# A change to a kernel

A Trainium2 kernel in raw Bass. Each change is traced through the code before it is run; then its result is given, and at the end why.

## The inputs

From the reference program:

~~~python
D_MODEL = 1024
BATCH = 1
SEQ = 512
DEPTH = 2
DEC_BATCH = 8
DEC_SEQ = 8
PAST_LEN = 4096
PAGE_SIZE = 128
N_AB = (DEPTH + 1) // 2
N_C = DEPTH // 2
D_A = D_MODEL // 2
POOL_WINDOWS = (2, 4, 8, 16)
N_POOL_GROUPS = len(POOL_WINDOWS)
POOL_GROUP = D_A // N_POOL_GROUPS
POOL_BUF = max(POOL_WINDOWS) - 1
D_B = D_MODEL // 2
CONV_K = 31
CONV_BUF = CONV_K - 1
D_C = D_MODEL
H_C = 8
CHUNK = 128
D_FF = 2816
FFN_K = 3
FFN_BUF = FFN_K - 1
EPS = 1e-6
kernel_name = "pool_conv_sgu_hybrid_step"
_drawn_inputs = setup_inputs
def setup_inputs(seed: int = 0) -> dict:
    key = jax.random.key(seed)
    ks = jax.random.split(key, 32)
    f32 = jnp.float32
    def nrm(k, shape, scale):
        return jax.random.normal(k, shape, f32) * scale
    return {
        "x_prompt": nrm(ks[0], (BATCH, SEQ, D_MODEL), 1.0),
        "x_sample": nrm(ks[1], (DEC_BATCH, DEC_SEQ, D_MODEL), 1.0),
        "state_pool": nrm(ks[2], (N_AB, DEC_BATCH, POOL_BUF, D_A), 1.0),
        "state_conv": nrm(ks[3], (N_AB, DEC_BATCH, CONV_BUF, D_B), 0.5),
        "state_ffn": nrm(ks[4], (DEPTH, DEC_BATCH, FFN_BUF, 2 * D_FF), 1.0),
        "mix_norm": 1.0 + nrm(ks[5], (DEPTH, D_MODEL), 0.02),
        "w_in_ab": nrm(ks[6], (N_AB, D_MODEL, D_A + 2 * D_B), D_MODEL ** -0.5),
        "pool_w": nrm(ks[7], (N_AB, N_POOL_GROUPS, POOL_GROUP, POOL_GROUP), POOL_GROUP ** -0.5),
        "pool_scale": 0.5 + nrm(ks[8], (N_AB, D_A), 0.05),
        "conv_w": nrm(ks[9], (N_AB, CONV_K, D_B), CONV_K ** -0.5),
        "conv_b": nrm(ks[10], (N_AB, D_B), 0.02),
        "conv_norm_g": 1.0 + nrm(ks[11], (N_AB, D_B), 0.02),
        "conv_norm_b": nrm(ks[12], (N_AB, D_B), 0.02),
        "w_out_ab": nrm(ks[13], (N_AB, D_A + D_B, D_MODEL), (D_A + D_B) ** -0.5),
        "w_in_c": nrm(ks[14], (N_C, D_MODEL, 2 * D_C), D_MODEL ** -0.5),
        "sgu_norm_g": 1.0 + nrm(ks[15], (N_C, D_C), 0.02),
        "sgu_norm_b": nrm(ks[16], (N_C, D_C), 0.02),
        "sgu_w": nrm(ks[17], (N_C, H_C, CHUNK, CHUNK), 0.5 * CHUNK ** -0.5),
        "sgu_bias": 1.0 + nrm(ks[18], (N_C, H_C, CHUNK), 0.1),
        "w_out_c": nrm(ks[19], (N_C, D_C, D_MODEL), D_C ** -0.5),
        "ffn_norm": 1.0 + nrm(ks[20], (DEPTH, D_MODEL), 0.02),
        "w_up": nrm(ks[21], (DEPTH, D_MODEL, 2 * D_FF), D_MODEL ** -0.5),
        "ffn_conv_w": nrm(ks[22], (DEPTH, FFN_K, 2 * D_FF), FFN_K ** -0.5),
        "ffn_conv_b": nrm(ks[23], (DEPTH, 2 * D_FF), 0.02),
        "w_down": nrm(ks[24], (DEPTH, D_FF, D_MODEL), D_FF ** -0.5),
        "final_norm": 1.0 + nrm(ks[25], (D_MODEL,), 0.02),
    }
def setup_inputs(seed=0):
    import zlib
    import numpy as np
    out = dict(_drawn_inputs(seed))
    spreads = {}
    factors = {'conv_b': 3.019,
     'conv_norm_g': 5.11,
     'conv_norm_b': 6.106,
     'sgu_norm_g': 23.207,
     'sgu_norm_b': 23.243,
     'ffn_conv_b': 3.2,
     'final_norm': 22.058,
     'pool_scale': 4.872,
     'ffn_norm': 2.768,
     'sgu_bias': 3.212}
    for name, (base, spread) in spreads.items():
        noise = np.random.default_rng([zlib.crc32(name.encode()), seed]).standard_normal(out[name].shape)
        drawn = base * np.exp(spread * noise) if base else spread * noise
        out[name] = __import__('jax').numpy.asarray(drawn.astype(out[name].dtype))
    for name, factor in factors.items():
        out[name] = (out[name] * factor).astype(out[name].dtype)
    return out
~~~

## The kernel

This version passes the check below. Parts that the changes do not touch are left out, as marked.

~~~python
from contextlib import ExitStack
import concourse.bass as bass
from concourse import mybir
F32 = mybir.dt.float32
F32R = mybir.dt.float32r
ALU = mybir.AluOpType
ACT = mybir.ActivationFunctionType
P = 128
PSUM_BANK = 512
WINDOWS = (2, 4, 8, 16)
def hybrid_trunk(nc, x, params, w_in_ab, pool_w, w_out_ab, w_in_c, w_out_c, w_up, w_down, gate_w, gate_bias,
                 gate_w_samples, pool_state, conv_state, ffn_state, state_pool, state_conv, y_prompt, y_sample,
                 pool_prompt, pool_old, pool_new, conv_prompt, conv_old, conv_new, sgu_v_prompt, sgu_v_sample,
                 ffn_rows):
    _, PR, D = y_prompt.shape
    NS, DS, _ = y_sample.shape
    SM = NS * DS
    T = PR + SM
    HALF = T // 2
    KD = D // P
    DH = D // 2
    KH = DH // P
    KF = w_down.shape[3] // P
    GROUPS = ((0, 8), (8, 8), (16, KF - 16))
# ... lines 25 to 31 stand in the diff
    CH = PR // P
    EPS = 1e-6
    RT = CH + 1
    U_IN0 = 0
    N_IN0 = 3 * KH
    U_OUT0 = U_IN0 + N_IN0
# ... lines 38 to 42 left out
    U_FFN = (U_FFN0, U_FFN1)
    N_UNITS = U_FFN1 + N_FFN
    U_GROUP = [sum(2 * n + KD for _, n in GROUPS[:g]) for g in range(len(GROUPS))]
    POOL_ORDER = tuple(reversed(range(KH)))
    PAIR_UNIT = (0, 3, 6, 9)
# ... lines 48 to 54 stand in the diff
    def tiles_of(u):
        if U_OUT0 <= u < U_FFN0:
            return KH
        for f in U_FFN:
            for b, (_, n) in zip(U_GROUP, GROUPS):
# ... lines 60 to 67 left out
    for name, n in param_tiles(KD, KH, KF, TAPS, FK):
# ... lines 69 to 72 left out
    GL = CB + PR + NS * (CB + DS)
    XL = PB + PR + NS * (PB + DS)
# ... lines 75 to 78 left out
    with ExitStack() as ctx:
        def sb(name, shape, dt=F32):
            return ctx.enter_context(nc.sbuf_tensor(name, shape, dt))
        def sem(name):
            return ctx.enter_context(nc.semaphore(name))
        ctx.enter_context(nc.allow_non_contiguous_dma(reason="small state rows"))
        X = sb("residual", [P, KD, T])
        xh = sb("x_hi", [P, KD, T], F32R)
        xl = sb("x_lo", [P, KD, T], F32R)
# ... lines 88 to 97 left out
        sq = sb("squares", [P, 2, T])
        sqacc = sb("squares_sum", [P, T])
# ... lines 100 to 106 left out
        arena = sb("arena", [P, ARENA])
# ... lines 108 to 117 left out
        conv_o = cut(0, KH, T)
# ... lines 119 to 126 left out
        glu = cut(XA0 + KH * XL, KH, GL)
# ... lines 128 to 144 left out
        block_w = cut(G0 + 2 * KD * P + T, KD, SM)[0:SM]
        PS = ctx.enter_context(nc.psum_tensor("psum", [P, 8, PSUM_BANK], F32))
        acc = lambda slot: PS[:, 2 * slot:2 * slot + 2, 0:HALF]
        S0, S1, M0, M1 = 4, 5, 6, 7
        halves = lambda v: v.rearrange("p (a t) -> p a t", a=2)
        smp = lambda v, n=DS: v.rearrange("p (s t) -> p s t", t=n)
        ld_x = [sem(f"ld_x{k}") for k in range(KD)]
        ld_p0, ld_par, ld_pw = sem("ld_p0"), sem("ld_par"), sem("ld_pool_w")
        ld_ps, ld_cs, ld_fs = sem("ld_pool_state"), sem("ld_conv_state"), sem("ld_ffn_state")
        ld_gw, ld_gb = sem("ld_gate_w"), sem("ld_gate_b")
        raw_ready = [sem("raw_ready0"), sem("raw_ready1")]
        hi_ready, lo_ready, unit_done, acc_free = sem("w_hi_ready"), sem("w_lo_ready"), sem("unit_done"), sem("acc_free")
        const_ready, ident_ready, corr_ready = sem("const_ready"), sem("ident_ready"), sem("corr_ready")
        states_ready = sem("states_ready")
        xh_ready, xl_ready = sem("xh_ready"), sem("xl_ready")
        sq_ready, sq_added = sem("sq_ready"), sem("sq_added")
        var_mm, std_ready, rinv_ready, diag_ready = sem("var_mm"), sem("std_ready"), sem("rinv_ready"), sem("diag_ready")
        bc_mm, rstd_ready = sem("bc_mm"), sem("rstd_ready")
# ... lines 163 to 168 stand in the diff
        pool_mm, hh_ready, h_lo_ready = sem("pool_mm"), sem("hh_ready"), sem("h_lo_ready")
        ya_read, ya_hi, ya_ready = sem("ya_read"), sem("ya_hi"), sem("ya_ready")
        mean_mm, cent_ready = sem("mean_mm"), sem("cent_ready")
        csq_ready, csq_added = sem("csq_ready"), sem("csq_added")
        cn_ready, cs_ready = sem("cn_ready"), sem("cs_ready")
        st_out = sem("st_out")
        tap0_ready, tap1_ready, tap_ready = sem("tap0_ready"), sem("tap1_ready"), sem("tap_ready")
        silu_ready, h_ready, pad_ready, stash_ready = sem("silu_ready"), sem("h_ready"), sem("pad_ready"), sem("stash_ready")
        st_ffn, gw_ready = sem("st_ffn"), sem("gate_w_ready")
        vsum = sem("vsum")
        vsq_ready, vsq_added = sem("vsq_ready"), sem("vsq_added")
        vn_ready, va_ready, v_T = sem("vn_ready"), sem("va_ready"), sem("v_T")
        vrow_ready, st_v, z_mm, zb_ready = sem("vrow_ready"), [sem("st_v0"), sem("st_v1")], sem("z_mm"), sem("zb_ready")
        uz_ready = sem("uz_ready")
        y_row_done = sem("y_row_done")
        xg_ready, y_T, yrow_ready, y_scaled, st_y = sem("xg_ready"), sem("y_T"), sem("yrow_ready"), sem("y_scaled"), sem("st_y")
        st_state = sem("st_state")
# ... lines 186 to 191 left out
        def _(sp):
            def load(slot, u, src):
                if not isinstance(u, int) or u >= 2:
                    sp.wait_ge(lo_ready, u - 1)
                sp.dma_start(w_raw[slot][:, 0:src.shape[1]], src).then_inc(raw_ready[slot], 16)
# ... lines 197 to 204 left out
            for k in range(KD):
                sp.dma_start(X[:, k, :], x[:, k, :]).then_inc(ld_x[k], 16)
# ... lines 207 to 211 left out
            for u in range(2, N_IN0):
                load(u % 2, U_IN0 + u, w_in_ab[u])
                if u == 3:
                    sp.dma_start(poolw[:, :, :], pool_w).then_inc(ld_pw, 16)
                    sp.dma_start(pool_old[:, :, :], state_pool[0, :, DS:PB, :]).then_inc(st_state, 16)
                    sp.dma_start(conv_old[:, :, :], state_conv[0, :, DS:CB, :]).then_inc(st_state, 16)
# ... lines 218 to 220 left out
            for layer in range(2):
# ... lines 222 to 224 left out
                for (t0, n), ub in zip(GROUPS, U_GROUP):
# ... lines 226 to 228 left out
            for n, r in enumerate((0, 2, CH)):
# ... lines 230 to 232 left out
                else:
                    sp.dma_start(ys_rows, y_rows[P - SM:P, CH, :]).then_inc(st_y, 16)
            sp.wait_ge(st_state, 16 * 2)
            sp.wait_ge(st_out, 16 * 4)
            sp.wait_ge(st_ffn, 16 * 2)
            sp.wait_ge(st_v[0], 16 * KD)
            sp.wait_ge(st_v[1], 16 * KD)
# ... lines 240 to 247 stand in the diff
                                                start=(first and n == 0), stop=(final and n == 2))
                return last
            def weights(u):
                pe.wait_ge(lo_ready, u + 1)
                if not isinstance(u, int) or u >= 2:
                    pe.wait_ge(acc_free, u - 1)
            def unit(q, u, nk, rh, rl, ready=None, base=0, middle=None, r0=0, order=None):
                weights(u)
                order = order or range(nk)
                for at, k in enumerate(order):
                    if ready is not None:
                        pe.wait_ge(ready, base + at + 1)
                    last = products(q, k, r0 + k, nk, rh, rl, at == 0, at == nk - 1)
                    if middle is not None and at == nk // 2:
                        middle()
                last.then_inc(unit_done, 1)
            def two_units(u, nk, rh, rl, ready, base):
                for q in range(2):
                    weights(u + q)
                    for k in range(nk - 1):
                        if q == 0:
                            pe.wait_ge(ready, base + k + 1)
                        products((u + q) % 4, k, k, nk, rh, rl, k == 0, False)
                pe.wait_ge(ready, base + nk)
                for q in range(2):
                    products((u + q) % 4, nk - 1, nk - 1, nk, rh, rl, False, True).then_inc(unit_done, 1)
            def row_sums(src, first=True, final=True, bank=S0, at=0):
                for r in range(RT):
                    lo = r * P if r < CH else T - P
                    last = nc.tensor.matmul(PS[:, bank, at + r:at + r + 1], src[:, lo:lo + P], ones[:, 0:1],
                                            start=(first and r == 0), stop=(final and r == RT - 1),
                                            skip_group_check=True)
                return last
            def spread(r):
                pe.wait_ge(diag_ready, r + 1)
                nc.tensor.matmul(PS[:, M0, 0:PR], ones[:, :], diag[:, 0:CH, :], start=True, stop=True)
                nc.tensor.matmul(PS[:, M1, 0:SM], ones[:, :], diag[:, CH, P - SM:P], start=True, stop=True)\
                    .then_inc(bc_mm, 1)
            def norm_sums(n, r, bank=S0, at=0):
                pe.wait_ge(sq_added, (KD - 1) * (n + 1))
# ... lines 288 to 312 stand in the diff
                if c:
                    pe.wait_ge(conv_whole, c)
                else:
                    pe.wait_ge(acc_free, U_IN0 + 3)
                for n in range(PE_TAPS):
                    k = V_TAPS + n
                    pe.wait_ge(tap_w_ready, PE_TAPS * c + n + 1)
                    last = nc.tensor.matmul(PS[:, S0, 0:PR], tap_w[:, n, :], glu[:, c, k:k + PR],
                                            start=(n == 0), stop=(n == PE_TAPS - 1))
                last.then_inc(conv_mm, 1)
            def pool_map(n, slot, free):
                pe.wait_ge(d_ready, n + 1)
                pe.wait_ge(acc_free, free)
# ... lines 326 to 332 left out
                nc.tensor.matmul(PS[:, 2 * slot, 0:SM], w, d_t[n][:, PR:T], start=True, stop=True).then_inc(pool_mm, 1)
            def conv_mean(c):
                for half in range(2):
                    last = nc.tensor.matmul(PS[:, M0 + half, 0:HALF], ones[:, :],
# ... lines 337 to 339 left out
            def in_units(*us):
                for u in us:
                    unit(u % 4, U_IN0 + u, KD, xh, xl)
# ... lines 343 to 345 left out
            pool_map(0, 0, U_IN0 + 7)
# ... lines 347 to 349 left out
            pool_map(1, 1, U_IN0 + 10)
# ... lines 351 to 353 left out
            pool_map(2, 0, U_IN0 + 11)
            conv_taps(3)
            pool_map(3, 1, U_IN0 + 12)
            pe.wait_ge(ya_read, 6)
            def ya_unit(m, middle=None):
                unit(m % 4, U_OUT0 + m, KH, hh, hl, ya_ready if m == 0 else None, 0, middle, order=POOL_ORDER)
# ... lines 360 to 365 stand in the diff
            ya_unit(1)
            ya_unit(2)
            ya_unit(3)
            pe.wait_ge(csq_added, KH - 1)
# ... lines 370 to 378 left out
            def plain_units(u0, nk, rh, rl, n):
                with pe.Fori(0, n // 4) as i:
                    for q in range(4):
                        unit(q, i * 4 + (u0 + q), nk, rh, rl)
# ... lines 383 to 408 left out
            def out_rows(j, m):
# ... lines 410 to 414 left out
                nc.tensor.transpose(PS[:, M1, 0:P], xg[:, j, T - P:T], ident[:, :]).then_inc(y_T, 1)
# ... lines 416 to 424 left out
            def v_turn(m):
# ... lines 426 to 432 left out
                nc.tensor.transpose(PS[0:SM, M1, 0:P], V[:, m, PR:T], ident[:, :]).then_inc(v_T, 1)
            def gate(m):
# ... lines 435 to 445 left out
            def v_mean():
                pe.wait_ge(vsum, KD - 1)
                for half in range(2):
                    last = nc.tensor.matmul(PS[:, S0 + half, 0:HALF], ones[:, :],
                                            sq[:, 0, half * HALF:(half + 1) * HALF], start=True, stop=True)
                last.then_inc(mean_mm, 1)
            def v_var():
                pe.wait_ge(vsq_added, KD - 1)
                pe.wait_ge(cent_ready, KH + KD)
                row_sums(sqacc).then_inc(var_mm, 1)
# ... lines 456 to 479 left out
            pe.wait_ge(sq_added, (KD - 1) * 4 + KD - 2)
            row_sums(sqacc, final=False)
            pe.wait_ge(sq_ready, KD * 5)
            row_sums(sq[:, 1, :], first=False).then_inc(var_mm, 1)
            out_rows(1, KD - 1)
        @block.scalar
        def _(act):
            act.dma_start(par[:, 0:NP0], params[:, 0:NP0]).then_inc(ld_p0, 16)
            def split(slot, u, pair, nk):
                act.wait_ge(raw_ready[slot % 2], (pair + 1) * 16)
                if not isinstance(u, int) or u >= 4:
                    act.wait_ge(unit_done, u - 3)
                nc.scalar.activation(w_hi[slot][:, 0:nk * P], w_raw[slot % 2][:, 0:nk * P], ACT.Copy).then_inc(hi_ready, 1)
            def split_n(u):
                if u < N_UNITS:
                    split(u % 4, u, u // 2, tiles_of(u))
# ... lines 496 to 498 left out
            def gain_hi(n, m, gname, gi):
                act.wait_ge(*((ld_x[m], 16) if n == 0 else (acc_free, X_FINAL[n] + m + 1)))
                nc.scalar.activation(xh[:, m, :], X[:, m, :], ACT.Identity, bias=0.0,
                                     scale=pcol(gname, gi)).then_inc(xh_ready, 1)
            def square(n, m, r):
                if m == 0:
                    if r:
                        act.wait_ge(var_mm, r)
                        act.wait_ge(bc_mm, r)
                    if n == 1:
# ... lines 509 to 514 stand in the diff
                act.wait_ge(var_mm, r + 1)
                nc.scalar.activation(std[:, :], PS[:, bank, at:at + RT], ACT.Sqrt, bias=eps[:, 0:1],
                                     scale=1.0 / width).then_inc(std_ready, 1)
            def take_rstd(r, dst):
                act.wait_ge(bc_mm, r + 1)
                nc.scalar.activation(dst[:, 0:PR], PS[:, M0, 0:PR], ACT.Copy)
                nc.scalar.activation(dst[:, PR:T], PS[:, M1, 0:SM], ACT.Copy).then_inc(rstd_ready, 1)
            def table_for(n, func):
                nc.scalar.activation(table[:, n:n + 1], eps[:, 0:1], func)
            act.wait_ge(const_ready, 2)
            table_for(0, ACT.Sqrt)
            act.wait_ge(ld_p0, 16)
            for m in range(KD):
                gain_hi(0, m, "mix_norm", m)
# ... lines 529 to 548 stand in the diff
                else:
                    act.wait_ge(ld_par, 16)
                    act.wait_ge(ident_ready, 1)
                for n in range(PE_TAPS):
# ... lines 553 to 559 stand in the diff
                g = POOL_ORDER[n]
                act.wait_ge(acc_free, U_IN0 + POOL_UNIT[n] + 1)
                new = smp(xa[:, g, PB + PR:XL], PB + DS)[:, :, PB:]
                nc.scalar.activation(d_t[n][:, 0:PR], xa[:, g, PB:PB + PR], ACT.Copy, scale=-float(WINDOWS[g]))
                nc.scalar.activation(smp(d_t[n][:, PR:T]), new, ACT.Copy, scale=-float(WINDOWS[g])).then_inc(wx_ready, 1)
                nc.scalar.activation(smp(new_x[:, g, :]), new, ACT.Copy).then_inc(new_packed, 1)
            def pool_hi(n, slot):
                g = POOL_ORDER[n]
                act.wait_ge(pool_mm, n + 1)
                if n == 0:
                    act.wait_ge(pool_scale_ready, 1)
                nc.scalar.activation(d_t[n][:, PR:T], PS[:, 2 * slot, 0:SM], ACT.Identity, bias=0.0,
                                     scale=pcol("pool_scale", g)).then_inc(ya_read, 1)
                nc.scalar.activation(d_t[n][:, 0:PR], PS[:, M0, 0:PR], ACT.Identity, bias=0.0,
# ... lines 574 to 589 stand in the diff
                    diagonals(u // 3 - 1)
                if u == 8:
                    pool_hi(0, 0)
                if u == 11:
                    pool_hi(1, 1)
            diagonals(3)
            window_x(3)
            table_for(1, ACT.Sqrt)
            pool_hi(2, 0)
            split_n(U_OUT0 + 3)
            pool_hi(3, 1)
            for c in range(KH):
                last = nc.scalar.activation(smp(new_glu[:, c, :]), smp(glu[:, c, CB + PR:GL], CB + DS)[:, :, CB:],
                                            ACT.Copy)
            last.then_inc(new_packed, 1)
            def states_out():
                act.wait_ge(new_packed, KH + 1)
                act.wait_ge(acc_free, U_IN0 + N_IN0)
# ... lines 608 to 610 left out
                act.dma_start(conv_prompt, glu[:, :, PR:PR + CB]).then_inc(st_out, 16)
                act.dma_start(conv_new, new_glu).then_inc(st_out, 16)
            def conv_square(c):
# ... lines 614 to 616 left out
                nc.scalar.activation(d_t[c], conv_o[:, c, :], ACT.Square).then_inc(csq_ready, 1)
            def conv_silu(c):
# ... lines 619 to 622 left out
                nc.scalar.activation(hh[:, KH + c, :], conv_o[:, c, :], ACT.Copy).then_inc(hh_ready, 1)
# ... lines 624 to 643 left out
            def ffn(layer):
                n = 2 * layer + 1
                r = (2, 5)[layer]
                for g, ((t0, nt), ub) in enumerate(zip(GROUPS, U_GROUP)):
# ... lines 648 to 656 left out
                    def step(i, ahead, before=None, start=False):
                        for j in range(2):
                            ahead(j)
                            if start and j == 0:
                                root(r, D)
                                take_rstd(r, rstd)
                            if j == 0 and before is not None:
                                product_hi(before)
                            act.wait_ge(acc_free, i * 2 + (u0 + j + 1))
                            act.wait_ge(pad_ready, (i + c0) * 2 + (j + 1))
                            ti = i + (t0 + j * KF)
                            nc.scalar.activation(cv[:, j, :], up[:, j, 0:CL], ACT.Identity,
                                                 bias=pcol("ffn_conv_b", ti + layer * 2 * KF),
                                                 scale=pcol("ffn_conv_w", ti + layer * FK * 2 * KF)).then_inc(tap0_ready, 1)
                            if j == 0:
                                act.wait_ge(tap_ready, (i + c0) * 2 + 1)
                                nc.scalar.activation(cv[:, 0, :], cv[:, 0, :], ACT.Silu).then_inc(silu_ready, 1)
# ... lines 674 to 736 left out
            def v_take(m):
# ... lines 738 to 743 left out
                nc.scalar.activation(v_rows[m % 2][0:SM, CH, :], PS[0:SM, M1, 0:P], ACT.Copy).then_inc(vrow_ready, 1)
                act.wait_ge(vrow_ready, 2 * m + 2)
                act.dma_start(sgu_v_prompt[0, 0, :, m * P:(m + 1) * P], v_rows[m % 2][:, CH - 1, :]).then_inc(st_v[m % 2], 16)
                act.dma_start(sgu_v_sample[0, :, :, m * P:(m + 1) * P].rearrange("s t p -> (s t) p"),
                              v_rows[m % 2][0:SM, CH, :]).then_inc(st_v[m % 2], 16)
# ... lines 749 to 789 left out
        def _(pool):
# ... lines 791 to 800 left out
            def split(slot, u, nk):
                pool.wait_ge(hi_ready, u + 1)
                nc.gpsimd.tensor_tensor(w_lo[slot][:, 0:nk * P], w_raw[slot % 2][:, 0:nk * P],
                                        w_hi[slot][:, 0:nk * P].bitcast(F32), ALU.subtract).then_inc(lo_ready, 1)
# ... lines 805 to 820 stand in the diff
            def windows(n):
                g = POOL_ORDER[n]
                pool.wait_ge(acc_free, U_IN0 + POOL_UNIT[n] + 1)
                if n == 0:
# ... lines 825 to 829 left out
                src, lo, width = xa[:, g, :], 0, 1
                for level in range(g + 1):
                    dst = pool_tmp[level % 2]
                    lo += width
                    nc.gpsimd.tensor_tensor(dst[:, lo:XL], src[:, lo:XL], src[:, lo - width:XL - width], ALU.add)\
# ... lines 835 to 840 left out
                nc.gpsimd.tensor_tensor(src[:, PB:PB + w - 1], src[:, PB:PB + w - 1], corr[:, c0:c0 + w - 1], ALU.mult)\
# ... lines 842 to 845 left out
                nc.gpsimd.tensor_tensor(d_t[n][:, 0:PR], src[:, PB:PB + PR], d_t[n][:, 0:PR], ALU.add)
                nc.gpsimd.tensor_tensor(smp(d_t[n][:, PR:T]), smp(src[:, PB + PR:XL], PB + DS)[:, :, PB:],
                                        smp(d_t[n][:, PR:T]), ALU.add).then_inc(d_ready, 1)
            def pool_lo(n):
                g = POOL_ORDER[n]
# ... lines 851 to 857 stand in the diff
                if u == 9:
                    pool_lo(0)
            windows(3)
            pool_lo(1)
            pool_lo(2)
            split_n(U_OUT0 + 3)
            pool_lo(3)
            for m in range(1, 2 * KD):
                split_n(U_OUT0 + m + 3)
            pool.wait_ge(st_out, 16 * 4)
            pool.wait_ge(xl_ready, 2 * KD)
            nc.gpsimd.memset(up[:, :, 0:FB], 0.0).then_inc(pads_zero, 1)
            def ffn(layer):
                for g, ((t0, nt), ub) in enumerate(zip(GROUPS, U_GROUP)):
# ... lines 872 to 879 left out
                    def step(i, ahead, start=False):
                        for j in range(2):
                            if start and layer == 0 and j == 0:
                                pool.wait_ge(ld_fs, 16)
                            if not (layer == 0 and start):
                                pool.wait_ge(tap_ready, (i + c0) * 2 + (j - 1))
                            pads(j, i)
                            ahead(j)
                            pool.wait_ge(acc_free, i * 2 + (u0 + j + 1))
                            ti = i + (t0 + j * KF)
                            dst = stash[:, :, ti:ti + 1] if isinstance(ti, int) else stash[:, :, bass.ds(ti, 1)]
                            nc.gpsimd.tensor_copy(dst[:, 0:FB, :].rearrange("p r o -> p (r o)"), up[:, j, PR:PR + FB])\
                                .then_inc(stash_ready, 1)
                            nc.gpsimd.tensor_copy(
                                dst[:, FB:, :].rearrange("p (s r) o -> p s (r o)", r=FB),
                                smp(up[:, j, FB + PR:UL], FB + DS)[:, :, DS:DS + FB]).then_inc(stash_ready, 1)
                    first = 0
                    if g == 0:
                        for e in range(2):
                            step(e, lambda j: split_n(u0 + 2 * e + j + 3), start=(e == 0))
                        first = 1
# ... lines 901 to 910 left out
            for m in range(KD):
                split_n(U_IN1 + m + 3)
                if m == 2:
# ... lines 914 to 916 left out
                    nc.gpsimd.affine_select(out=block_w, in_=block_w, compare_op=ALU.is_ge, fill=0.0, base=0,
                                            pattern=[[0, KD], [1, SM]], channel_multiplier=-1).then_inc(gw_ready, 1)
                if m == 1:
                    pool.wait_ge(acc_free, U_IN1 + 2)
                    pool.wait_ge(bc_mm, 4)
                    nc.gpsimd.tensor_tensor(sq[:, 0, :], V[:, 0, :], V[:, 1, :], ALU.add).then_inc(vsum, 1)
                elif m > 1:
                    pool.wait_ge(acc_free, U_IN1 + m + 1)
                    pool.wait_ge(vsum, m - 1)
                    nc.gpsimd.tensor_tensor(sq[:, 0, :], sq[:, 0, :], V[:, m, :], ALU.add).then_inc(vsum, 1)
# ... lines 927 to 929 left out
            pool.wait_ge(xl_ready, 4 * KD)
# ... lines 931 to 935 left out
        def _(dve):
            def x_lo(n, m, gname, gi):
                dve.wait_ge(xh_ready, KD * n + m + 1)
                nc.vector.scalar_tensor_tensor(out=xl[:, m, :], in0=X[:, m, :], scalar=pcol(gname, gi),
                                               in1=xh[:, m, :].bitcast(F32), op0=ALU.mult, op1=ALU.subtract)\
                    .then_inc(xl_ready, 1)
            def add_square(n, m):
                dve.wait_ge(sq_ready, KD * n + m + 1)
                if m > 1:
                    dve.wait_ge(sq_added, (KD - 1) * n + m - 1)
                nc.vector.tensor_tensor(sqacc[:, :], sqacc[:, :], sq[:, m % 2, :], ALU.add).then_inc(sq_added, 1)
            def residual(u, m):
                dve.wait_ge(unit_done, u + 1)
                nc.vector.tensor_tensor(halves(X[:, m, :]), acc(u % 2), halves(X[:, m, :]), ALU.add)\
                    .then_inc(acc_free, 1)
            def factors(r):
# ... lines 952 to 954 left out
                if r < 6:
                    for t in range(RT):
                        last = nc.vector.tensor_scalar(diag[:, t, :], ident[:, :], rinv[:, t:t + 1], None, ALU.mult)
                    last.then_inc(diag_ready, 1)
            def scaled(u, dst):
                dve.wait_ge(unit_done, u + 1)
                nc.vector.tensor_tensor(halves(dst), acc(u % 2), halves(rstd[:, :]), ALU.mult).then_inc(acc_free, 1)
            def scaled_padded(slot, u, dst, pad):
                dve.wait_ge(unit_done, u + 1)
                nc.vector.tensor_tensor(dst[:, pad:pad + HALF], PS[:, 2 * slot, 0:HALF], rstd[:, 0:HALF], ALU.mult)
                nc.vector.tensor_tensor(dst[:, pad + HALF:pad + PR], PS[:, 2 * slot + 1, 0:PR - HALF],
                                        rstd[:, HALF:PR], ALU.mult)
                n = NS * (pad + DS)
# ... lines 968 to 983 stand in the diff
            def make_glu(c):
                if c == 0:
                    dve.wait_ge(pads_zero, 2)
# ... lines 987 to 1065 stand in the diff
            for c in range(KH):
                nc.vector.scalar_tensor_tensor(out=halves(conv_o[:, c, :]), in0=PS[:, M0:M1 + 1, 0:HALF],
                                               scalar=-1.0 / DH, in1=halves(conv_o[:, c, :]), op0=ALU.mult,
                                               op1=ALU.add).then_inc(cent_ready, 1)
            residual(U_OUT0 + 1, 1)
            for c in (0, 2):
                dve.wait_ge(csq_ready, c + 2)
                nc.vector.tensor_tensor(d_t[c], d_t[c], d_t[c + 1], ALU.add).then_inc(csq_added, 1)
            dve.wait_ge(csq_added, 2)
            nc.vector.tensor_tensor(d_t[0], d_t[0], d_t[2], ALU.add).then_inc(csq_added, 1)
# ... lines 1076 to 1080 left out
            def conv_norm(c):
                nc.vector.tensor_tensor(conv_o[:, c, :], conv_o[:, c, :], rstd[:, :], ALU.mult).then_inc(cn_ready, 1)
# ... lines 1083 to 1097 left out
            for m in range(KD):
                dve.wait_ge(acc_free, U_OUT0 + m + 1)
# ... lines 1100 to 1103 left out
            def ffn(layer):
                n = 2 * layer + 1
                r = (2, 5)[layer]
                for g, ((t0, nt), ub) in enumerate(zip(GROUPS, U_GROUP)):
                    u0 = U_FFN[layer] + ub
                    c0 = layer * KF + t0
                    def product_lo(i):
# ... lines 1111 to 1117 left out
                        nc.vector.tensor_tensor(smp(lo_[:, PR:T]), smp(cv[:, 2, PR:PR + NS * (FB + DS)], FB + DS)[:, :, FB:],
                                                smp(hi_[:, PR:T].bitcast(F32)), ALU.subtract).then_inc(h_lo_ready, 1)
                    def step(i, before=None):
                        for j in range(2):
                            u = i * 2 + (u0 + j)
                            if layer or g or not isinstance(i, int) or i > 0:
                                dve.wait_ge(stash_ready, (i + c0) * 4 + (2 * j - 2))
                            scaled_padded(j, u, up[:, j, :], FB)
                            if j == 0 and before is not None:
                                product_lo(before)
                            dve.wait_ge(tap0_ready, (i + c0) * 2 + (j + 1))
                            ti = i + (t0 + j * KF)
                            for k in range(1, FK):
                                if k > 1:
                                    dve.wait_ge(tap1_ready, (i + c0) * 2 + (j + 1))
                                nc.vector.scalar_tensor_tensor(
                                    out=cv[:, j, :], in0=up[:, j, k:k + CL],
                                    scalar=pcol("ffn_conv_w", ti + (layer * FK + k) * 2 * KF), in1=cv[:, j, :],
                                    op0=ALU.mult, op1=ALU.add).then_inc(tap1_ready if k == 1 else tap_ready, 1)
                        dve.wait_ge(silu_ready, i + c0 + 1)
                        dve.wait_ge(tap_ready, (i + c0) * 2 + 2)
                        nc.vector.tensor_tensor(cv[:, 2, :], cv[:, 0, :], cv[:, 1, :], ALU.mult).then_inc(h_ready, 1)
# ... lines 1140 to 1181 left out
            def v_center(m):
                nc.vector.scalar_tensor_tensor(out=halves(V[:, m, :]), in0=PS[:, S0:S1 + 1, 0:HALF],
                                               scalar=-1.0 / D, in1=halves(V[:, m, :]), op0=ALU.mult,
                                               op1=ALU.add).then_inc(cent_ready, 1)
            def add_v_square(m):
# ... lines 1187 to 1189 left out
                nc.vector.tensor_tensor(sqacc[:, :], sqacc[:, :], sq[:, m % 2, :], ALU.add).then_inc(vsq_added, 1)
# ... lines 1191 to 1226 left out
            for n, r in enumerate((0, 2, CH)):
                if r < CH:
                    rows = y_rows[:, r, :]
                    nc.vector.tensor_scalar(rows, rows, rinv[:, r:r + 1], None, ALU.mult).then_inc(y_row_done, 1)
                else:
                    rows = y_rows[P - SM:P, CH, :]
                    nc.vector.tensor_scalar(rows, rows, rinv[P - SM:P, CH:CH + 1], None, ALU.mult).then_inc(y_row_done, 1)
def param_tiles(KD, KH, KF, TAPS, FK):
    return [("mix_norm", 2 * KD), ("ffn_norm", 2 * KD), ("final_norm", KD), ("pool_scale", KH), ("conv_b", KH),
            ("conv_norm_g", KH), ("conv_norm_b", KH), ("sgu_norm_g", KD), ("sgu_norm_b", KD), ("conv_w", TAPS * KH),
            ("ffn_conv_w", 2 * FK * 2 * KF), ("ffn_conv_b", 2 * 2 * KF)]
def kernel(**inputs):
# ... lines 1239 to 1245 left out
    kh = dh // P
    kf = a["w_down"].shape[1] // P
    taps, fk = a["conv_w"].shape[1], a["ffn_conv_w"].shape[1]
    pb, cb, fb = (a["state_pool"].shape[2], taps - 1, fk - 1)
    def columns(w, order):
        k, n = w.shape
# ... lines 1252 to 1258 stand in the diff
    tokens = np.concatenate([a["x_prompt"].reshape(pr, d), a["x_sample"].reshape(ns * ds, d)])
    gw = a["sgu_w"][0]
    samples = np.zeros((ns, ds, kd, ns, ds), np.float32)
    for s in range(ns):
        samples[s, :, :, s, :] = gw[:, :ds, :ds].transpose(2, 0, 1)
    arrays = {
        "x": tokens.reshape(pr + ns * ds, kd, P).transpose(2, 1, 0),
        "params": np.concatenate([a[name].reshape(-1, P) for name, _ in param_tiles(kd, kh, kf, taps, fk)]).T,
# ... lines 1267 to 1275 left out
        "gate_w_samples": samples.reshape(ns * ds, kd, ns * ds),
# ... lines 1277 to 1306 left out
~~~

## The check

Each version is built for the chip and then run in the instruction-level simulator with its race detector on. The run must end, and the outputs must be finite and agree with the reference within bounds. A version can fail by a data race, a semaphore race, a deadlock, NaN or inf, wrong values, a read of memory that it has not written, or a refusal by the build. The simulator fills memory that was never written with NaN and refuses most reads of bytes that still belong to an earlier tile.

## Change 1, to the kernel above

~~~diff
--- before.py
+++ after.py
@@ -25,7 +25,7 @@
     PB = state_pool.shape[2]
     CB = state_conv.shape[2]
     TAPS = CB + 1
-    PE_TAPS = 8
+    PE_TAPS = 10
     V_TAPS = TAPS - PE_TAPS
     FB = ffn_state.shape[3] // NS
     FK = FB + 1
@@ -48,7 +48,7 @@
     POOL_UNIT = (2, 5, 8, 11)
     IN0 = [None] * N_IN0
     for c, u in enumerate(PAIR_UNIT):
-        IN0[u], IN0[u + 1] = KH + c, 2 * KH + c
+        IN0[u], IN0[u + 1] = 2 * KH + c, KH + c
     for g, u in zip(POOL_ORDER, POOL_UNIT):
         IN0[u] = g
     assert KH == 4 and not any(u % 4 for u in (U_OUT0, U_FFN0, U_IN1, U_OUT1, U_FFN1, *U_GROUP))
@@ -163,6 +163,7 @@
         sig_ready, glu_ready = sem("sig_ready"), sem("glu_ready")
         conv_step, pads_zero = sem("conv_step"), sem("pads_zero")
         tap_w_ready, conv_mm, conv_whole = sem("tap_w_ready"), sem("conv_mm"), sem("conv_whole")
+        conv_samples = sem("conv_samples")
         new_packed = sem("new_packed")
         wx_ready, win_step, d_ready = sem("window_x_ready"), sem("win_step"), sem("d_ready")
         pool_scale_ready = sem("pool_scale_ready")
@@ -240,8 +241,10 @@
             sp.wait_ge(st_y, 16 * RT)
         @block.tensor
         def _(pe):
-            def products(q, k, r_at, nk, rh, rl, first, final, slot=None):
+            def products(q, k, r_at, nk, rh, rl, first, final, slot=None, lo=None):
                 for n, (w, r) in enumerate(((w_hi, rh), (w_hi, rl), (w_lo, rh))):
+                    if n == 2 and lo is not None:
+                        pe.wait_ge(lo_ready, lo + 1)
                     for half in range(2):
                         last = nc.tensor.matmul(PS[:, 2 * (q % 2 if slot is None else slot) + half, 0:HALF], w[q][:, k * P:(k + 1) * P],
                                                 r[:, r_at, half * HALF:(half + 1) * HALF],
@@ -288,25 +291,28 @@
                 if n == 0:
                     pe.wait_ge(const_ready, 1)
                 row_sums(sqacc, bank=bank, at=at).then_inc(var_mm, 1)
-            def first_products(k):
-                for q in range(2):
-                    if k == 0:
-                        weights(q)
-                    pe.wait_ge(xl_ready, k + 1)
-                    last = products(q, k, k, KD, xh, xl, k == 0, k == KD - 1)
-                    if k == KD - 1:
-                        last.then_inc(unit_done, 1)
+            def first_products(q, k):
+                if k == 0:
+                    pe.wait_ge(hi_ready, q + 1)
+                pe.wait_ge(xl_ready, k + 1)
+                last = products(q, k, k, KD, xh, xl, k == 0, k == KD - 1, lo=q if k == 0 else None)
+                if k == KD - 1:
+                    last.then_inc(unit_done, 1)
             def third_unit():
                 pe.wait_ge(lo_ready, U_IN0 + 3)
                 for k in range(KD):
-                    if k == 2:
+                    if k == 1:
                         norm_sums(0, 0, M1, P)
-                    if k == KD - 2:
+                    if k == 4:
                         spread(0)
                     last = products(2, k, k, KD, xh, xl, k == 0, k == KD - 1, 2)
                 last.then_inc(unit_done, 1)
-            for k in range(KD):
-                first_products(k)
+            for q in range(2):
+                for k in range(2):
+                    first_products(q, k)
+            for k in range(2, KD):
+                for q in range(2):
+                    first_products(q, k)
             third_unit()
             def conv_taps(c):
                 pe.wait_ge(glu_ready, 2 * c + 2)
@@ -360,6 +366,7 @@
             ya_unit(0)
             pe.wait_ge(ya_read, 2 * KH)
             pe.wait_ge(conv_whole, KH)
+            pe.wait_ge(conv_samples, KH)
             for c in range(KH):
                 last = conv_mean(c)
             last.then_inc(mean_mm, 1)
@@ -509,6 +516,9 @@
                         act.wait_ge(st_out, 16 * 4)
                 elif m >= 3:
                     act.wait_ge(sq_added, (KD - 1) * n + m - 2)
+                if n == 0 and m == 0:
+                    nc.scalar.activation(PS[:, M0:M1 + 1, 0:HALF], halves(X[:, m, :]), ACT.Square).then_inc(sq_ready, 1)
+                    return
                 dst = sqacc[:, :] if m == 0 else sq[:, m % 2, :]
                 nc.scalar.activation(dst, X[:, m, :], ACT.Square).then_inc(sq_ready, 1)
             def root(r, width, bank=S0, at=0):
@@ -529,20 +539,22 @@
                 if m < 2:
                     split_n(m)
                 square(0, m, 0)
-            split_n(2)
+                if m >= KD - 2:
+                    split_n(m - KD + 4)
             act.wait_ge(ld_ps, 16)
             for c in range(KH):
                 last = nc.scalar.activation(smp(xa[:, c, PB + PR:XL], PB + DS)[:, :, 0:PB], smp(pool_rows[:, c, :], PB),
                                             ACT.Copy)
             last.then_inc(states_ready, 1)
-            root(0, D, M1, P)
             act.wait_ge(ld_cs, 16)
             for c in range(KH):
                 last = nc.scalar.activation(smp(glu[:, c, CB + PR:GL], CB + DS)[:, :, 0:CB], smp(conv_rows[:, c, :], CB),
                                             ACT.Copy)
             last.then_inc(states_ready, 1)
+            root(0, D, M1, P)
+            table_for(1, ACT.Sigmoid)
             take_rstd(0, rstd)
-            split_n(3)
+            split_n(4)
             def diagonals(c):
                 if c:
                     act.wait_ge(conv_mm, c)
@@ -553,7 +565,7 @@
                     nc.scalar.activation(tap_w[:, n, :], ident[:, :], ACT.Copy,
                                          scale=pcol("conv_w", (TAPS - PE_TAPS + n) * KH + c)).then_inc(tap_w_ready, 1)
             def sigmoid(p):
-                act.wait_ge(acc_free, PAIR_UNIT[p] + 2)
+                act.wait_ge(acc_free, PAIR_UNIT[p] + 1)
                 gate_t = ag[:, 2 * (p % 2) + 1, :]
                 nc.scalar.activation(gate_t, gate_t, ACT.Sigmoid).then_inc(sig_ready, 1)
             def window_x(n):
@@ -574,16 +586,15 @@
                                      scale=pcol("pool_scale", g)).then_inc(ya_read, 1)
                 act.wait_ge(ya_read, 2 * n + 2)
                 nc.scalar.activation(hh[:, g, :], d_t[n], ACT.Copy).then_inc(ya_hi, 1)
+            sigmoid(0)
             diagonals(0)
             for g in range(KH):
                 last = nc.scalar.activation(pcol("pool_scale", g), pcol("pool_scale", g), ACT.Copy, scale=1.0 / WINDOWS[g])
             last.then_inc(pool_scale_ready, 1)
-            for u in range(1, N_IN0):
-                if u in (5, 8, 11):
+            for u in range(2, N_IN0):
+                if u - 1 in PAIR_UNIT:
                     sigmoid(u // 3)
                 split_n(u + 3)
-                if u == 1:
-                    sigmoid(0)
                 if u in (3, 6, 9):
                     window_x(u // 3 - 1)
                 if u in (6, 9):
@@ -805,16 +816,8 @@
             def split_n(u):
                 if u < N_UNITS:
                     split(u % 4, u, tiles_of(u))
-            def add_square(m):
-                pool.wait_ge(sq_ready, m + 1)
-                if m > 1:
-                    pool.wait_ge(sq_added, m - 1)
-                nc.gpsimd.tensor_tensor(sqacc[:, :], sqacc[:, :], sq[:, m % 2, :], ALU.add).then_inc(sq_added, 1)
-            split_n(0)
-            split_n(1)
-            for m in range(1, KD):
-                add_square(m)
-            split_n(2)
+            for u in range(4):
+                split_n(u)
             nc.gpsimd.memset(xa[:, :, 0:PB], 0.0).then_inc(pads_zero, 1)
             nc.gpsimd.memset(glu[:, :, 0:CB], 0.0).then_inc(pads_zero, 1)
             steps = [0]
@@ -851,7 +854,7 @@
                 pool.wait_ge(ya_hi, n + 1)
                 nc.gpsimd.tensor_tensor(hl[:, g, :], d_t[n], hh[:, g, :].bitcast(F32), ALU.subtract)\
                     .then_inc(ya_ready, 1)
-            for u in range(N_IN0):
+            for u in range(1, N_IN0):
                 split_n(u + 3)
                 if u in (3, 6, 9):
                     windows(u // 3 - 1)
@@ -968,16 +971,23 @@
                 nc.vector.tensor_tensor(smp(dst[:, pad + PR:pad + PR + n], pad + DS)[:, :, pad:],
                                         smp(PS[:, 2 * slot + 1, PR - HALF:HALF]), smp(rstd[:, PR:T]), ALU.mult)\
                     .then_inc(acc_free, 1)
+            squares_acc = PS[:, M0:M1 + 1, 0:HALF]
             for k in range(KD):
                 x_lo(0, k, "mix_norm", k)
+                if k:
+                    dve.wait_ge(sq_ready, k + 1)
+                    if k > 1:
+                        dve.wait_ge(sq_added, k - 1)
+                    nc.vector.tensor_tensor(halves(sqacc[:, :]) if k == KD - 1 else squares_acc, squares_acc,
+                                            halves(sq[:, k % 2, :]), ALU.add).then_inc(sq_added, 1)
             factors(0)
             dve.wait_ge(rstd_ready, 1)
             def evacuate(u):
                 if u in POOL_UNIT:
                     scaled_padded(2 if u == 2 else u % 2, U_IN0 + u, xa[:, IN0[u], :], PB)
                     return
-                gate = u not in PAIR_UNIT
-                p = PAIR_UNIT.index(u - gate)
+                gate = u in PAIR_UNIT
+                p = PAIR_UNIT.index(u if gate else u - 1)
                 if p >= 2:
                     dve.wait_ge(glu_ready, 2 * p - 2)
                 scaled(U_IN0 + u, ag[:, 2 * (p % 2) + gate, :])
@@ -987,79 +997,89 @@
                     dve.wait_ge(states_ready, 2)
                     dve.wait_ge(ld_par, 16)
                 a_t, g_t = ag[:, 2 * (c % 2), :], ag[:, 2 * (c % 2) + 1, :]
+                dve.wait_ge(acc_free, U_IN0 + PAIR_UNIT[c] + 2)
                 dve.wait_ge(sig_ready, c + 1)
                 nc.vector.tensor_tensor(glu[:, c, CB:CB + PR], a_t[:, 0:PR], g_t[:, 0:PR], ALU.mult)\
                     .then_inc(glu_ready, 1)
                 nc.vector.tensor_tensor(smp(glu[:, c, CB + PR:GL], CB + DS)[:, :, CB:], smp(a_t[:, PR:T]),
                                         smp(g_t[:, PR:T]), ALU.mult).then_inc(glu_ready, 1)
             steps_made = [0]
-            half_taps = (slice(0, PR // 2), slice(PR // 2, PR))
             def conv(c, first, end):
                 dve.wait_ge(glu_ready, 2 * c + 2)
                 if first == 0:
-                    behind.update(a=0, b=0, s=0)
-                def step(chain, out, k, acc, win, last):
+                    behind.update(p=0, s=0, r=0)
+                def step(chain, out, k, acc, win, last=False):
                     w = pcol("conv_w", k * KH + c)
                     if behind[chain]:
                         dve.wait_ge(conv_step, behind[chain])
                         ins = nc.vector.scalar_tensor_tensor(out=out if last else acc, in0=win, scalar=w, in1=acc,
                                                              op0=ALU.mult, op1=ALU.add)
+                    elif chain == "r":
+                        ins = nc.vector.tensor_scalar(acc, win, w, None, ALU.mult)
                     else:
                         ins = nc.vector.tensor_scalar(acc, win, w, pcol("conv_b", c), ALU.mult, ALU.add)
                     ins.then_inc(conv_step, 1)
                     steps_made[0] += 1
                     behind[chain] = steps_made[0]
-                def sample_step(k):
-                    step("s", smp(conv_o[:, c, PR:T]), k, smp(PS[:, M1, 0:SM]),
-                         smp(glu[:, c, CB + PR:GL], CB + DS)[:, :, k:k + DS], k == V_TAPS - 1)
+                new = smp(conv_o[:, c, PR:T])
+                samples = lambda k: smp(glu[:, c, CB + PR:GL], CB + DS)[:, :, k:k + DS]
                 for k in range(first, end):
-                    for n, (chain, cols) in enumerate(zip("ab", half_taps)):
-                        step(chain, conv_o[:, c, cols], k, PS[:, S1, cols],
-                             glu[:, c, k + cols.start:k + cols.stop], k == V_TAPS - 1)
-                        if n == 0 and k < PE_TAPS:
-                            sample_step(V_TAPS + k)
-                    sample_step(k)
-            behind = dict(a=0, b=0, s=0)
+                    last = k == V_TAPS - 1
+                    step("p", conv_o[:, c, 0:PR], k, PS[:, S1, 0:PR], glu[:, c, k:k + PR], last)
+                    step("s", new, k, smp(PS[:, M1, 0:SM]), samples(k), last)
+                    if k % 2:
+                        step("r", None, V_TAPS + k // 2, smp(PS[:, M1, SM:2 * SM]), samples(V_TAPS + k // 2))
+            behind = dict(p=0, s=0, r=0)
+            CONV_STEPS = V_TAPS + TAPS
+            assert V_TAPS // 2 == PE_TAPS
             def combine(c):
                 dve.wait_ge(conv_mm, c + 1)
                 dve.wait_ge(conv_step, CONV_STEPS * (c + 1))
                 nc.vector.tensor_tensor(conv_o[:, c, 0:PR], PS[:, S0, 0:PR], conv_o[:, c, 0:PR], ALU.add)\
                     .then_inc(conv_whole, 1)
-            CONV_STEPS = 2 * V_TAPS + TAPS
+            def combine_samples(c):
+                dve.wait_ge(conv_step, CONV_STEPS * (c + 1))
+                nc.vector.tensor_tensor(conv_o[:, c, PR:T], PS[:, M1, SM:2 * SM], conv_o[:, c, PR:T], ALU.add)\
+                    .then_inc(conv_samples, 1)
             evacuate(0)
             evacuate(1)
             evacuate(2)
             make_glu(0)
-            conv(0, 0, 9)
+            conv(0, 0, 7)
             evacuate(3)
-            conv(0, 9, 16)
+            conv(0, 7, 14)
             evacuate(4)
-            conv(0, 16, V_TAPS)
+            conv(0, 14, V_TAPS)
             make_glu(1)
-            conv(1, 0, 7)
+            combine_samples(0)
+            conv(1, 0, 5)
             combine(0)
-            conv(1, 7, 12)
+            conv(1, 5, 8)
             evacuate(5)
-            conv(1, 12, 18)
+            conv(1, 8, 14)
             evacuate(6)
-            conv(1, 18, 21)
+            conv(1, 14, 19)
             evacuate(7)
-            conv(1, 21, V_TAPS)
+            conv(1, 19, V_TAPS)
             make_glu(2)
-            conv(2, 0, 7)
+            combine_samples(1)
+            conv(2, 0, 5)
             combine(1)
+            conv(2, 5, 9)
             evacuate(8)
-            conv(2, 7, 14)
+            conv(2, 9, 15)
             evacuate(9)
-            conv(2, 14, 21)
+            conv(2, 15, 20)
             evacuate(10)
-            conv(2, 21, V_TAPS)
+            conv(2, 20, V_TAPS)
             make_glu(3)
-            conv(3, 0, 8)
+            combine_samples(2)
+            conv(3, 0, 9)
             combine(2)
-            conv(3, 8, 14)
+            conv(3, 9, 15)
             evacuate(11)
-            conv(3, 14, V_TAPS)
+            conv(3, 15, V_TAPS)
+            combine_samples(3)
             combine(3)
             residual(U_OUT0, 0)
             dve.wait_ge(mean_mm, 1)
@@ -1252,7 +1272,7 @@
         return w.reshape(k // P, P, n // P, P).transpose(2, 1, 0, 3)[list(order)].reshape(len(order), P, k)
     in0 = []
     for c, g in enumerate(reversed(range(kh))):
-        in0 += [kh + c, 2 * kh + c, g]
+        in0 += [2 * kh + c, kh + c, g]
     up_order = [t + j * kf for t in range(kf) for j in range(2)]
     c_order = [*range(kd, 2 * kd), *range(kd)]
     state = lambda v, rows: v[0].reshape(ns, rows, kh, P).transpose(3, 2, 0, 1).reshape(P, kh, ns * rows)
~~~

### Trace

1. The diff, hunk by hunk.
 - `PE_TAPS` goes 8 to 10, so `V_TAPS` goes 23 to 21.
 - `IN0` swaps gate and value units; host `in0` swaps too.
 - `conv_samples` semaphore is new.
 - `products` gains `lo`, a delayed `lo_ready` wait.
 - `first_products(q, k)` waits on `hi_ready`; loop order changes; `third_unit` moves `norm_sums` to k=1 and `spread` to k=4.
 - PE waits `conv_samples` before `conv_mean`.
 - ACT `square(0,0)` writes PSUM banks 6 and 7; splits 2 and 3 move up; `root` follows both state copies; a Sigmoid `table_for(1)` is added.
 - `sigmoid` thresholds and places change.
 - Pool loses `add_square` and does four splits first.
 - DVE takes the first square additions, in M0/M1.
 - `evacuate`, `make_glu` and `conv` are rewritten into chains p, s, r; `combine_samples` is new; the schedule moves.

2. Sizes: PR=512, SM=64, T=576, HALF=288, KD=8, KH=4. Banks: S0=4, S1=5, M0=6, M1=7. Units 0 and 1 use banks 0-1 and 2-3; unit 2 uses slot 2, banks 4-5. PE taps are k=21..30, and `glu[:, c, 30:542]` ends at CB+PR=542, in range. The size lines of `tap_w` are left out; two more 128-column diagonals are 1 KiB per partition, and no total can be formed.

3. Does the weight permutation agree with its readers? Host order gives units 3c = gate c, 3c+1 = value c, 3c+2 = pool. `gate = u in PAIR_UNIT` makes evacuate(3) write `ag[:, 3]` and evacuate(4), with p=index(3)=1, write `ag[:, 2]`. `make_glu(1)` reads `ag[2]` as value and `ag[3]` as gate. They agree.

4. Can PE read a weight too early? `first_products(q,0)` waits `hi_ready` q+1, and before n=2 waits `lo_ready` q+1. For k=0, hi is used in n=0,1 and lo in n=2. Later k follow on the same queue. `xl_ready` k+1 implies xh, because `x_lo` waits for `xh_ready`. The units interleave across different banks, so the k=0 `start` flags do not clear each other. q=0,k=7 increments `unit_done` before q=1,k=7, so ACT's wait `unit_done >= 1` for split 4 means unit 0.

5. Square accumulation. ACT writes M0:M1, columns 0:288 of each, as fp32, which is legal. DVE k=1 waits `sq_ready` 2, so ACT's write is over and no bank is shared. Each add has one PSUM input and one SBUF input. The Trainium skill (VectorE and PSUM pages) allows at most one PSUM tensor input and asks for a wait on a same-engine read-after-write; k=2 waits `sq_added` 1, k=7 waits 6. `square(m)` for m=3 waits `sq_added` 1, which is the reader of `sq[1]` from m=1; m=7 waits 5, the reader of m=5. k=7 writes `sqacc` and makes the count 7, exactly what `norm_sums(0, 0, M1, P)` awaits. Up to this count nothing else increments it now, as Pool's adds are gone.

6. Does `row_sums` in M1 columns 128:133 collide with the accumulator? It runs after `sq_added` 7, when M0/M1 have been read. `root` reads those columns, then `std_ready`, `factors`, `diag_ready`, and only then `spread` writes M0 and M1. `take_rstd` reads after `bc_mm`. DVE touches M1 again only after `rstd_ready`. Every handover is ordered.

7. Startup deadlock? SP load 2 waits `lo_ready` 1, load 3 waits 2. ACT splits 2 and 3 at m=6 and 7 need only those loads. Pool's splits 0-3 need `hi_ready` 1-4. ACT square(7) needs `sq_added` 5, which needs only earlier ACT squares. PE `third_unit` needs `lo_ready` 3. ACT now waits `ld_cs` before `root`, while PE waits in `spread`. The issue line of `ld_cs` is left out; formerly it had to arrive before split 3, now before split 4, so that requirement with respect to weight splits is looser. The wait for states no longer stands ahead of split 3, and no cycle appears.

8. Are splits skipped or duplicated? ACT: 0,1,2,3, then 4, then u=2..11 gives 5..14, then 15 (`U_OUT0 + 3`). Pool: 0-3, u=1..11 gives 4..14, then 15. None is missing. The removed Pool block carried waits only for its own adds; the pad memsets keep `pads_zero` 2, awaited by `make_glu(0)`.

9. Sigmoids: sigmoid(0) waits `acc_free` 1; at u=4, 7, 10 come p=1, 2, 3 waiting 4, 7, 10. Unit 6's weights are split at u=3, so p=2 at u=7 does not await a later split; p=3 needs unit 9, split at u=6. `acc_free` 10 also passes through combine(1), whose diagonals(1) stand at u=6, and pool_hi(0) stands at u=8, both before u=10. pool_map(1) itself waits `acc_free` 10, so pool_hi(1) depends on evacuate(9). The exact PE order is partly left out, but the order of DVE's evacuations and combines is unchanged: 4, combine 0, 5, 6, 7, combine 1, 8, 9, 10, combine 2, 11.

10. `make_glu(c)` could read the value half before its evacuation completes, since `sig_ready` now covers only the gate. The added `dve.wait_ge(acc_free, U_IN0 + PAIR_UNIT[c] + 2)` counts that evacuation. Reuse: evacuate(6) writes `ag[1]` after `glu_ready` 2, when pair 0 has been multiplied, at least its prompt part; the sample part is `glu_ready` 2 itself. So the count 2p-2=2 covers both.

11. Convolution. p and s cover taps 0..20; r runs at odd k=1..19 and covers 21+0..21+9=30. Steps are 21+21+10=52, and `CONV_STEPS`=21+31=52. The splits 0-7-14-21, 0-5-8-14-19-21, 0-5-9-15-20-21 and 0-9-15-21 each cover all 21 once. A chain waits on its last count. The first r step is a plain multiply, so `conv_b` enters samples once through s. r is never last, so its `None` output is never used.

12. The r chain sits in M1 columns 64:128, s in 0:64, p in S1; PE taps use S0 and `pool_map` uses M0 and `2*slot`. No bank is shared between engines. `combine_samples(c)` waits 52(c+1), reads PSUM plus SBUF, and precedes conv(c+1), whose k=1 rewrites r. Its write and combine's write are disjoint columns.

13. Does `conv_mean` read complete data and overwrite M1 safely? PE waits `conv_whole` 4 and `conv_samples` 4; the latter follows the last r read. `ya_read` 8 frees M0. Centering on DVE waits `mean_mm`, which carries both counts.

14. The second write of `table[:, 1:2]` (Sqrt after Sigmoid) stays on ScalarE, which between the two waits in `pool_hi` for `ya_read`, incremented by its own later activations, and nothing printed reads it.

15. No fault is found. The riskiest new access is the accumulation in M0:M1 by ACT then DVE then PE; `sq_ready` 2 and `sq_added` 7 close it. The next riskiest is `conv_mean` over sample columns, closed by `conv_samples`. The residual risk lies in left-out layout lines and PE order. The forecast is a pass.

Verdict before the run: it passes the check (chance of passing: 85 in 100).

### Result

The version passed the check. It also gave the right result on a Trainium2 chip.

## Why change 1 passed

A near version failed with a data race:

~~~text
RaceCondition: Single-core race (core 0)
READ(arena) without proper synchronization with prior op WRITE(arena) which is DVE instruction #23, but this READ is only synchronized with DVE instructions through #22.
Prior Instruction I-10382 : DVE TensorTensor wait:S[unit_done]>=2 out=[dt.float32@arena_set+2304:[[14800, 128], [1, 576]]] in=[dt.float32@psum_set+1024:[[4096, 128], [512, 2], [1, 288]], dt.float32@rstd_set:[[576, 128], [1, 576]]] op=AluOpType.mult  update:S[acc_free]++1
[cut]
~~~

From that version to this one:

~~~diff
--- before.py
+++ after.py
@@ -998,4 +998,5 @@
                     dve.wait_ge(ld_par, 16)
                 a_t, g_t = ag[:, 2 * (c % 2), :], ag[:, 2 * (c % 2) + 1, :]
+                dve.wait_ge(acc_free, U_IN0 + PAIR_UNIT[c] + 2)
                 dve.wait_ge(sig_ready, c + 1)
                 nc.vector.tensor_tensor(glu[:, c, CB:CB + PR], a_t[:, 0:PR], g_t[:, 0:PR], ALU.mult)\
~~~

The easiest place to break was `make_glu`, which reads both halves of a pair from `ag`. The gate is now the first unit of each pair, and `sigmoid` waits only for `PAIR_UNIT[p] + 1`. So `sig_ready` proves that the gate is finished, but says nothing about the value half, which DVE evacuates one unit later. Before the change, the wait for `PAIR_UNIT[p] + 2` covered both halves.

The added line `dve.wait_ge(acc_free, U_IN0 + PAIR_UNIT[c] + 2)` restores the missing order. For c=0 it waits for `acc_free` 2, the increment of the unit 1 evacuation; for c=1, 2 and 3 it waits for 5, 8 and 11.

The near version lacked only this line. Its message names a DVE TensorTensor that waits for `unit_done` 2, multiplies by `rstd` into the arena and increments `acc_free`, which is the value evacuation of unit 1. The read is synchronized only through DVE #22, while the write is #23. The reader is not printed in full; likely it is the first multiply of `make_glu(0)`, reading `a_t`.

The deciding rule comes from the message: program order on DVE does not order this read after the write. The Trainium skill's VectorE page agrees that the DRAIN after each op does not make a same-engine read-after-write safe, and reports that AWS's compiler treats one as needing a semaphore.

The trace in hindsight. Step 10 decided it: it names the value half that `sig_ready` no longer covers and the wait that closes it.

Two statements are false. Step 12: "No bank is shared between engines". PE writes S0 and DVE's `combine` reads it; `conv_mm` and `conv_whole` order them, not separate banks. Step 7: `sq_added` 5 "needs only earlier ACT squares". It also needs DVE's `x_lo(0, 5, ...)`, which waits for `xh_ready` 6 from ACT's `gain_hi`; those also come earlier, so there is still no cycle.

Steps 2, 7 and 9 rested partly on left-out lines. The pass settles their doubts about space and deadlock in the build and simulator; the correct chip run is separate evidence.

To carry over. When two producer units swap order and a derived semaphore starts to cover only the first, check that a wait or an explicit drain also puts the reader of both results after the second unit's completion, even when writer and reader are both on VectorE.
